# Expert phase: deeper prefetch of token-row gathers on the GpSimd queue

A Trainium2 kernel in raw Bass, reviewed for correctness before it was run.

## The reference

~~~python
import jax, jax.numpy as jnp
from jax import lax
D_MODEL = 1024
BATCH = 1
SEQ = 1024
DEPTH = 1
D_MIX = D_MODEL
FOUR_W = D_MIX // 4
FOUR_HEADS = 4
FOUR_HD = FOUR_W // FOUR_HEADS
GMLP_W = D_MIX // 4
GMLP_HEADS = 4
GMLP_HD = GMLP_W // GMLP_HEADS
GMLP_CHUNK = 128
MLSTM_W = D_MIX - FOUR_W - GMLP_W
MLSTM_HEADS = 4
MLSTM_DV = MLSTM_W // MLSTM_HEADS
MLSTM_DQK = MLSTM_DV // 2
MLSTM_QK_W = MLSTM_HEADS * MLSTM_DQK
MLSTM_CHUNK = 128
CONV_K = 3
N_GATES = 4 * MLSTM_HEADS
SPLIT_SIZES = (FOUR_W, GMLP_W, GMLP_W, 2 * MLSTM_QK_W, MLSTM_W, MLSTM_W, N_GATES)
D_IN = FOUR_W + 2 * GMLP_W + 2 * MLSTM_QK_W + 2 * MLSTM_W + N_GATES
N_EXPERTS = 128
TOP_K = 8
D_EXPERT = D_MODEL // 4
MOE_BLOCK = 128
PLE_DIM = 256
EPS = 1e-6
F_BIAS_INIT = 3.0
kernel_name = "hybrid_fourier_gmlp_mlstm_moe_encoder"
def rmsnorm(x, g):
    xf = x.astype(jnp.float32)
    y = xf * lax.rsqrt(jnp.mean(xf * xf, axis=-1, keepdims=True) + EPS)
    return (y * g.astype(jnp.float32)).astype(x.dtype)
def layernorm(x, g, b):
    xf = x.astype(jnp.float32)
    mu = jnp.mean(xf, axis=-1, keepdims=True)
    xc = xf - mu
    y = xc * lax.rsqrt(jnp.mean(xc * xc, axis=-1, keepdims=True) + EPS)
    return (y * g.astype(jnp.float32) + b.astype(jnp.float32)).astype(x.dtype)
def fourier_mixer(z, w):
    B, S, _ = z.shape
    zh = z.reshape(B, S, FOUR_HEADS, FOUR_HD).astype(jnp.float32)
    f = jnp.fft.fft2(zh, axes=(1, 3), norm="ortho").real
    y = jnp.einsum('bshd,hde->bshe', f.astype(z.dtype), w)
    return y.reshape(B, S, FOUR_W)
def gmlp_mixer(zu, zv, ln_g, ln_b, ws, bs):
    B, S, _ = zu.shape
    u = jax.nn.gelu(zu)
    v = layernorm(jax.nn.gelu(zv), ln_g, ln_b)
    nc = S // GMLP_CHUNK
    vh = v.reshape(B, nc, GMLP_CHUNK, GMLP_HEADS, GMLP_HD)
    s = jnp.einsum('hij,bcjhd->bcihd', ws, vh) + bs.T[None, None, :, :, None]
    return u * s.reshape(B, S, GMLP_W)
def short_conv(x, w):
    C = x.shape[-1]
    return lax.conv_general_dilated(
        x, w[:, None, :], window_strides=(1,),
        padding=[(CONV_K // 2, CONV_K // 2)],
        dimension_numbers=('NWC', 'WIO', 'NWC'), feature_group_count=C)
def mlstm_dir(q, k, v, li, lf):
    B, H, S, DK = q.shape
    DV = v.shape[-1]
    L = MLSTM_CHUNK
    nc = S // L
    q = q.reshape(B, H, nc, L, DK)
    k = k.reshape(B, H, nc, L, DK)
    v = v.reshape(B, H, nc, L, DV)
    li = li.reshape(B, H, nc, L)
    lf = lf.reshape(B, H, nc, L)
    b = jnp.cumsum(lf, axis=-1)
    g = b[..., -1]
    a = g[..., None] - b + li
    m_loc = jnp.max(a, axis=-1)
    w = jnp.exp(a - m_loc[..., None])
    c_loc = jnp.einsum('bhcl,bhcld,bhcle->bhcde', w, k, v)
    n_loc = jnp.einsum('bhcl,bhcld->bhcd', w, k)
    def step(carry, xs):
        c, n, m = carry
        cl, nl, ml, gl = xs
        m_new = jnp.maximum(gl + m, ml)
        a_old = jnp.exp(gl + m - m_new)
        a_new = jnp.exp(ml - m_new)
        c2 = a_old[..., None, None] * c + a_new[..., None, None] * cl
        n2 = a_old[..., None] * n + a_new[..., None] * nl
        return (c2, n2, m_new), (c, n, m)
    init = (jnp.zeros((B, H, DK, DV), jnp.float32),
            jnp.zeros((B, H, DK), jnp.float32),
            jnp.zeros((B, H), jnp.float32))
    mv = lambda t: jnp.moveaxis(t, 2, 0)
    _, (c_prev, n_prev, m_prev) = lax.scan(step, init, (mv(c_loc), mv(n_loc), mv(m_loc), mv(g)))
    c_prev = jnp.moveaxis(c_prev, 0, 2)
    n_prev = jnp.moveaxis(n_prev, 0, 2)
    m_prev = jnp.moveaxis(m_prev, 0, 2)
    lower = jnp.tril(jnp.ones((L, L), dtype=bool))
    dmat = jnp.where(lower, b[..., :, None] - b[..., None, :] + li[..., None, :], -jnp.inf)
    m_intra = jnp.max(dmat, axis=-1)
    m_inter = b + m_prev[..., None]
    m_tot = jnp.maximum(m_intra, m_inter)
    s_mat = jnp.exp(dmat - m_tot[..., None]) * jnp.einsum('bhcjd,bhcsd->bhcjs', q, k)
    inter = jnp.exp(m_inter - m_tot)
    num = (jnp.einsum('bhcjs,bhcse->bhcje', s_mat, v)
           + inter[..., None] * jnp.einsum('bhcjd,bhcde->bhcje', q, c_prev))
    den = jnp.sum(s_mat, axis=-1) + inter * jnp.einsum('bhcjd,bhcd->bhcj', q, n_prev)
    h = num / jnp.maximum(jnp.abs(den), jnp.exp(-m_tot))[..., None]
    return h.reshape(B, H, S, DV)
def mlstm_mixer(zqk, zv, zo, zg, conv_w, gate_b, norm_g):
    B, S, _ = zv.shape
    H = MLSTM_HEADS
    qk = jax.nn.silu(short_conv(zqk, conv_w)).astype(jnp.float32)
    q = qk[..., :MLSTM_QK_W].reshape(B, S, H, MLSTM_DQK).transpose(0, 2, 1, 3) * (MLSTM_DQK ** -0.5)
    k = qk[..., MLSTM_QK_W:].reshape(B, S, H, MLSTM_DQK).transpose(0, 2, 1, 3)
    v = zv.astype(jnp.float32).reshape(B, S, H, MLSTM_DV).transpose(0, 2, 1, 3)
    gts = (zg.astype(jnp.float32) + gate_b.astype(jnp.float32)).reshape(B, S, 4, H).transpose(2, 0, 3, 1)
    i_f, f_f, i_b, f_b = gts[0], gts[1], gts[2], gts[3]
    h_fwd = mlstm_dir(q, k, v, i_f, jax.nn.log_sigmoid(f_f))
    flip = lambda t: jnp.flip(t, axis=2)
    h_bwd = flip(mlstm_dir(flip(q), flip(k), flip(v), flip(i_b), flip(jax.nn.log_sigmoid(f_b))))
    o = jax.nn.sigmoid(zo.astype(jnp.float32)).reshape(B, S, H, MLSTM_DV).transpose(0, 2, 1, 3)
    h = o * (h_fwd + h_bwd)
    mu = jnp.mean(h, axis=-1, keepdims=True)
    hc = h - mu
    h = hc * lax.rsqrt(jnp.mean(hc * hc, axis=-1, keepdims=True) + EPS)
    h = h.transpose(0, 2, 1, 3) * norm_g.astype(jnp.float32).reshape(H, MLSTM_DV)
    return h.reshape(B, S, MLSTM_W).astype(zv.dtype)
def swiglu(x, wg, wu, wd):
    return (jax.nn.silu(x @ wg) * (x @ wu)) @ wd
def moe(xm, router_w, router_b, wg, wu, wd, sg, su, sd):
    B, S, D = xm.shape
    T = B * S
    xt = xm.reshape(T, D)
    scores = jax.nn.sigmoid((xt @ router_w).astype(jnp.float32))
    _, idx = lax.top_k(scores + router_b.astype(jnp.float32), TOP_K)
    sel = jnp.take_along_axis(scores, idx, axis=1)
    gates = sel / jnp.sum(sel, axis=-1, keepdims=True)
    N = T * TOP_K
    flat_e = idx.reshape(N)
    flat_tok = jnp.repeat(jnp.arange(T, dtype=jnp.int32), TOP_K)
    flat_g = gates.reshape(N)
    order = jnp.argsort(flat_e)
    se, st, sgate = flat_e[order], flat_tok[order], flat_g[order]
    counts = jnp.bincount(flat_e, length=N_EXPERTS).astype(jnp.int32)
    pcounts = ((counts + MOE_BLOCK - 1) // MOE_BLOCK) * MOE_BLOCK
    offs = jnp.cumsum(counts) - counts
    pend = jnp.cumsum(pcounts)
    poffs = pend - pcounts
    ppos = poffs[se] + (jnp.arange(N, dtype=jnp.int32) - offs[se])
    n_blk = -(-N // MOE_BLOCK) + N_EXPERTS
    P = n_blk * MOE_BLOCK
    pad_tok = jnp.zeros((P,), jnp.int32).at[ppos].set(st)
    pad_g = jnp.zeros((P,), jnp.float32).at[ppos].set(sgate)
    blk_start = jnp.arange(n_blk, dtype=jnp.int32) * MOE_BLOCK
    blk_e = jnp.minimum(jnp.searchsorted(pend, blk_start, side='right'), N_EXPERTS - 1)
    def run_block(args):
        e, tok = args
        return swiglu(xt[tok], wg[e], wu[e], wd[e])
    ys = lax.map(run_block, (blk_e, pad_tok.reshape(n_blk, MOE_BLOCK)))
    routed = jnp.zeros((T, D), xt.dtype).at[pad_tok].add(
        ys.reshape(P, D) * pad_g[:, None].astype(ys.dtype))
    out = routed + swiglu(xt, sg, su, sd)
    return out.reshape(B, S, D)
def setup_inputs(seed: int = 0) -> dict:
    key = jax.random.key(seed)
    ks = jax.random.split(key, 26)
    nrm = lambda k, shape, scale: jax.random.normal(k, shape, jnp.float32) * scale
    gain = lambda k, shape: 1.0 + nrm(k, shape, 0.02)
    H = MLSTM_HEADS
    gate_off = jnp.concatenate([jnp.zeros((H,), jnp.float32), jnp.full((H,), F_BIAS_INIT, jnp.float32),
                                jnp.zeros((H,), jnp.float32), jnp.full((H,), F_BIAS_INIT, jnp.float32)])
    return {
        "x": nrm(ks[0], (BATCH, SEQ, D_MODEL), 1.0),
        "p": nrm(ks[1], (DEPTH, BATCH, SEQ, PLE_DIM), 1.0),
        "norm1_g": gain(ks[2], (DEPTH, D_MODEL)),
        "w_in": nrm(ks[3], (DEPTH, D_MODEL, D_IN), D_MODEL ** -0.5),
        "four_w": nrm(ks[4], (DEPTH, FOUR_HEADS, FOUR_HD, FOUR_HD), FOUR_HD ** -0.5),
        "gmlp_ln_g": gain(ks[5], (DEPTH, GMLP_W)),
        "gmlp_ln_b": nrm(ks[6], (DEPTH, GMLP_W), 0.02),
        "gmlp_ws": nrm(ks[7], (DEPTH, GMLP_HEADS, GMLP_CHUNK, GMLP_CHUNK), GMLP_CHUNK ** -0.5),
        "gmlp_bs": 1.0 + nrm(ks[8], (DEPTH, GMLP_HEADS, GMLP_CHUNK), 0.1),
        "mlstm_conv_w": nrm(ks[9], (DEPTH, CONV_K, 2 * MLSTM_QK_W), CONV_K ** -0.5),
        "mlstm_gate_b": gate_off + nrm(ks[10], (DEPTH, N_GATES), 0.1),
        "mlstm_norm_g": gain(ks[11], (DEPTH, MLSTM_W)),
        "w_out": nrm(ks[12], (DEPTH, D_MIX, D_MODEL), D_MIX ** -0.5),
        "norm2_g": gain(ks[13], (DEPTH, D_MODEL)),
        "router_w": nrm(ks[14], (DEPTH, D_MODEL, N_EXPERTS), D_MODEL ** -0.5),
        "router_b": nrm(ks[15], (DEPTH, N_EXPERTS), 0.01),
        "exp_w_gate": nrm(ks[16], (DEPTH, N_EXPERTS, D_MODEL, D_EXPERT), D_MODEL ** -0.5),
        "exp_w_up": nrm(ks[17], (DEPTH, N_EXPERTS, D_MODEL, D_EXPERT), D_MODEL ** -0.5),
        "exp_w_down": nrm(ks[18], (DEPTH, N_EXPERTS, D_EXPERT, D_MODEL), D_EXPERT ** -0.5),
        "sh_w_gate": nrm(ks[19], (DEPTH, D_MODEL, D_EXPERT), D_MODEL ** -0.5),
        "sh_w_up": nrm(ks[20], (DEPTH, D_MODEL, D_EXPERT), D_MODEL ** -0.5),
        "sh_w_down": nrm(ks[21], (DEPTH, D_EXPERT, D_MODEL), D_EXPERT ** -0.5),
        "ple_w_in": nrm(ks[22], (DEPTH, PLE_DIM, D_MODEL), PLE_DIM ** -0.5),
        "ple_w_gate": nrm(ks[23], (DEPTH, D_MODEL, D_MODEL), D_MODEL ** -0.5),
        "ple_norm_g": gain(ks[24], (DEPTH, D_MODEL)),
        "final_norm_g": gain(ks[25], (D_MODEL,)),
    }
def reference(x, p, norm1_g, w_in, four_w, gmlp_ln_g, gmlp_ln_b, gmlp_ws, gmlp_bs,
              mlstm_conv_w, mlstm_gate_b, mlstm_norm_g, w_out, norm2_g, router_w, router_b,
              exp_w_gate, exp_w_up, exp_w_down, sh_w_gate, sh_w_up, sh_w_down,
              ple_w_in, ple_w_gate, ple_norm_g, final_norm_g):
    split_idx = []
    acc = 0
    for s in SPLIT_SIZES[:-1]:
        acc += s
        split_idx.append(acc)
    h = x
    for i in range(DEPTH):
        a = rmsnorm(h, norm1_g[i])
        z = a @ w_in[i]
        zf, zu, zv, zqk, zmv, zo, zg = jnp.split(z, split_idx, axis=-1)
        mix = jnp.concatenate([
            fourier_mixer(zf, four_w[i]),
            gmlp_mixer(zu, zv, gmlp_ln_g[i], gmlp_ln_b[i], gmlp_ws[i], gmlp_bs[i]),
            mlstm_mixer(zqk, zmv, zo, zg, mlstm_conv_w[i], mlstm_gate_b[i], mlstm_norm_g[i]),
        ], axis=-1)
        h = h + mix @ w_out[i]
        h = h + moe(rmsnorm(h, norm2_g[i]), router_w[i], router_b[i],
                    exp_w_gate[i], exp_w_up[i], exp_w_down[i],
                    sh_w_gate[i], sh_w_up[i], sh_w_down[i])
        e = p[i] @ ple_w_in[i]
        h = h + rmsnorm(jax.nn.sigmoid(h @ ple_w_gate[i]) * e, ple_norm_g[i])
    return rmsnorm(h, final_norm_g)
_drawn_inputs = setup_inputs
def setup_inputs(seed=0):
    import zlib
    import numpy as np
    out = dict(_drawn_inputs(seed))
    spreads = {}
    factors = {'gmlp_ln_g': 26.025,
     'gmlp_ln_b': 25.806,
     'mlstm_norm_g': 12.65,
     'ple_norm_g': 17.041,
     'final_norm_g': 7.82,
     'gmlp_bs': 5.603,
     'norm2_g': 5.484,
     'router_b': 3.792}
    for name, (base, spread) in spreads.items():
        noise = np.random.default_rng([zlib.crc32(name.encode()), seed]).standard_normal(out[name].shape)
        drawn = base * np.exp(spread * noise) if base else spread * noise
        out[name] = __import__('jax').numpy.asarray(drawn.astype(out[name].dtype))
    for name, factor in factors.items():
        out[name] = (out[name] * factor).astype(out[name].dtype)
    return out
~~~

## The kernel before

This version passed the check below.

Parts that the change does not touch are left out, as marked.

~~~python
import numpy as np
import concourse.bass as bass
from concourse import mybir
from contextlib import ExitStack
F32 = mybir.dt.float32
I32 = mybir.dt.int32
ALU = mybir.AluOpType
ACT = mybir.ActivationFunctionType
AX = mybir.AxisListType
P = 128
S, D = 1024, 1024
T = S // P
KD = D // P
FW, GW = 256, 256
H = 4
DV, DK = 128, 64
DV1 = DV + 1
NE, TOPK, DE = 128, 8, 256
PLE = 256
EPS = 1e-6
NI = 192
DUMP = P
NW = 3
NEG = -1.0e30
C_ZF, C_ZU, C_ZV, C_QK, C_MV, C_ZO, C_ZG, C_END = 0, 256, 512, 768, 1280, 1792, 2304, 2320
K_ID, K_REV, K_UP, K_REVUP, K_NEGF, K_NEGB, K_STRICT, K_ONES, K_IOTA, K_DC, K_DS, K_T128, K_PART, K_TOK, K_EPS, K_LEN = (
    0, 128, 256, 384, 512, 640, 768, 896, 1024, 1216, 1280, 1344, 1352, 1353, 1361, 1362)
def shape_constants():
# ... lines 29 to 42 left out
    c[:, K_DC:K_DC + 64] = np.tile(np.cos(ang) / 256.0, (2, 1))
    c[:, K_DS:K_DS + 64] = np.tile(-np.sin(ang) / 256.0, (2, 1))
# ... lines 45 to 57 left out
def mixers(nc, ctx, io, cst, mixT):
    def sb(name, shape, dt=F32):
        return ctx.enter_context(nc.sbuf_tensor(name, shape, dt))
    def sem(name):
        return ctx.enter_context(nc.semaphore(name))
# ... lines 63 to 109 left out
    NST = 2 * 2 * T * DV1
# ... lines 111 to 125 left out
    ps = ctx.enter_context(nc.psum_tensor("ps_mix", [P, 8, 512], F32))
# ... lines 127 to 151 left out
    UN = units()
# ... lines 153 to 162 left out
    NA_UN, ND_UN = a, d
    GATE_AFTER = {u: g for g, u in enumerate(range(1, 7), 1)}
    def tok(t):
        return slice(t * P, (t + 1) * P)
    with nc.Block() as block:
        @block.sync
        def _(sp):
# ... lines 170 to 187 left out
        @block.gpsimd
        def _(pool):
            pool.memset(bd[:, :, :, :], 0.0).then_inc(bd_zero, 1)
            pool.memset(mv[:, :, :, DV:DV1], 1.0).then_inc(ready, 1)
            pool.memset(raw[:, 0:1], 0.0).then_inc(ready, 1)
            pool.memset(raw[:, S + 1:S + 2], 0.0).then_inc(ready, 1)
        @block.scalar
        def _(act):
# ... lines 196 to 269 left out
        def _(v):
# ... lines 271 to 335 left out
            def evacuate(u):
# ... lines 337 to 339 left out
                if kind == "qk":
# ... lines 341 to 344 left out
                    link(v.tensor_copy(raw[:, 1 + hf * 512:513 + hf * 512], src))
                    v.sem_inc(zev_dve, 1)
                    if hf == 1:
                        link(v.tensor_scalar(qkT[:, c, :], raw[:, 0:S], cw[:, c, 0:1], None, ALU.mult))
# ... lines 349 to 376 left out
            for c in range(T):
                for dr in range(2):
# ... lines 379 to 394 left out
                    for q in range(2):
                        link(v.tensor_scalar(tmp[:, 0:DV1], ps[:, 6 + m % 2, q * DV1:q * DV1 + DV1],
                                             ao[:, 1, q, dr * 8 + c:dr * 8 + c + 1], None, ALU.mult))
                        link(v.scalar_tensor_tensor(st[:, q, dr, c + 1, :], st[:, q, dr, c, :],
                                                    ao[:, 0, q, dr * 8 + c:dr * 8 + c + 1], tmp[:, 0:DV1], ALU.mult, ALU.add))
                    v.sem_inc(st_done, 1)
            for m in range(2 * T):
                t, dr = m // 2, m % 2
# ... lines 403 to 426 left out
                if dr == 0:
                    link(v.tensor_tensor(hv, pn[:, :, :, 0:DV], rb, ALU.mult))
                    v.sem_inc(hs_done, 1)
                    continue
                tv = tmp[:, :].rearrange("p (q e n) -> p e q n", q=2, e=2)
                link(v.tensor_tensor(tv, pn[:, :, :, 0:DV], rb, ALU.mult))
                v.sem_inc(hs_done, 1)
                t4 = tmp[:, :].rearrange("p (h n) -> p h n", h=H)
                link(v.tensor_tensor(hm[:, :, :], hm[:, :, :], t4, ALU.add))
# ... lines 436 to 438 left out
                link(v.tensor_tensor(zo[:, t, :, :], zo[:, t, :, :], st4[:, 0, :, None].to_broadcast([P, H, DV]), ALU.subtract))
                v.sem_inc(hc_done, 1)
                v.wait_ge(hq_done, t + 1)
                link(v.tensor_reduce(vs[:, 4 * t:4 * t + 4], t4, AX.X, ALU.add))
                v.sem_inc(vs_done, 1)
            v.wait_ge(sd_done, 2)
            link(v.reciprocal(rv[:, :], rv[:, :]))
# ... lines 446 to 632 left out
def route(nc, ctx, io, cst, mixT, tab):
    def sb(name, shape, dt=F32):
        return ctx.enter_context(nc.sbuf_tensor(name, shape, dt))
    def sem(name):
        return ctx.enter_context(nc.semaphore(name))
# ... lines 638 to 657 left out
    M, G, V = sb("M", [P, T, NE]), sb("G", [P, T, NE]), sb("V", [P, T, NE])
# ... lines 659 to 666 left out
    R = sb("R", [P, NE])
    ind = sb("ind", [P, NI])
    ind2 = sb("ind2", [P, NE])
    A = sb("A", [P, 2, P])
    B = sb("B", [P, 2, 2 * NI])
# ... lines 672 to 675 left out
    ps = ctx.enter_context(nc.psum_tensor("ps_route", [P, 8, 512], F32))
# ... lines 677 to 687 left out
    def tok(t):
        return slice(t * P, (t + 1) * P)
    with nc.Block() as block:
        @block.sync
        def _(sp):
# ... lines 693 to 742 left out
        def _(v):
# ... lines 744 to 787 left out
            link(v.tensor_copy(bo[:, :], ps[:, 7, 4:6]))
            link(v.tensor_tensor(ec[:, 0:1], bo[:, 0:1], nba[:, 0:1], ALU.add))
            link(v.tensor_scalar(ec[:, 1:2], bo[:, 0:1], float(P), 1.0, ALU.mult, ALU.add))
            v.tensor_scalar(R[:, :], ident, ec[:, 1:2], None, ALU.mult).then_inc(cols_done, 1)
            link(v.tensor_scalar(t43[:, 0:42], iota[:, 1:43], float(NW), bo[:, 1:2], ALU.mult, ALU.is_le))
            link(v.tensor_reduce(ec[:, 2:3], t43[:, 0:42], AX.X, ALU.add))
            link(v.scalar_tensor_tensor(ec[:, 3:4], ec[:, 2:3], -float(NW), bo[:, 1:2], ALU.mult, ALU.add))
            link(v.tensor_scalar(ec[:, 4:5], ec[:, 2:3], 48.0, 48.0, ALU.mult, ALU.add))
            link(v.tensor_scalar(ec[:, 5:6], bo[:, 0:1], 1.0, None, ALU.add))
            link(v.tensor_scalar(e0[:, :], iota, bo[:, 0:1], None, ALU.is_ge))
            link(v.scalar_tensor_tensor(ind[:, :], iota, ec[:, 0:1], e0[:, :], ALU.is_lt, ALU.mult))
            v.tensor_scalar(ind2[:, :], iota[:, 0:NE], bo[:, 1:2], nba[:, 1:2], ALU.is_equal, ALU.mult).then_inc(cols_done, 1)
            v.wait_ge(v_pe, 1)
            link(v.tensor_tensor(V[:, :, :].rearrange("p t n -> p (t n)"), ps[:, 4:6, :].rearrange("p a n -> p (a n)"),
                                 M[:, :, :].rearrange("p t n -> p (t n)"), ALU.mult))
            v.sem_inc(v_done, 1)
            for t in range(T):
                link(v.max(V8[:, t * 8:t * 8 + 8], V[:, t, :]))
            v.wait_ge(rows_pe, 1)
            v.tensor_copy(tab["item"][0:1, 0:NI, :], ps[0:1, 7, 8:8 + 2 * NI].rearrange("p (a n) -> p n a", a=2)).then_inc(rows_ev, 1)
            v.tensor_copy(tab["expert"][0:1, 0:NE], ps[0:1, 6, 0:NE]).then_inc(rows_ev, 1)
            link(v.memset(tab["free"][0:1, 0:NW], 1))
            v.tensor_copy(tab["free"][0:1, NW:NE], ps[0:1, 6, NE + NW - 2:2 * NE - 2]).then_inc(rows_ev, 1)
            v.tensor_copy(tab["totals"][0:1, :], ps[0:1, 6, 2 * NE:2 * NE + 2]).then_inc(rows_ev, 1)
            link(v.tensor_scalar(V8[:, :], V8[:, :], 1.0, None, ALU.subtract))
            link(v.tensor_copy(it32[:, :], V8[:, :]))
            link(v.tensor_scalar(it32[:, :], it32[:, :], 7, None, ALU.arith_shift_right))
            link(v.tensor_copy(itf[:, :], it32[:, :]))
            link(v.scalar_tensor_tensor(pf8[:, :], itf[:, :], -float(P), V8[:, :], ALU.mult, ALU.add))
            link(v.tensor_scalar(V8[:, :], V8[:, :], 1.0, None, ALU.add))
            for t in range(T):
                for k in range(8):
                    c = t * 8 + k
                    link(v.scalar_tensor_tensor(e0[:, 0:NE], V[:, t, :], V8[:, c:c + 1], G[:, t, :], ALU.is_equal, ALU.mult, accum_out=g8[:, c:c + 1]))
                    if c >= 2:
                        v.wait_ge(ab_used, c - 1)
                    v.tensor_scalar(A[:, c % 2, :], iota[:, 0:P], pf8[:, c:c + 1], None, ALU.is_equal).then_inc(ab_done, 1)
                    v.tensor_scalar(B[:, c % 2, 0:NI], iota, itf[:, c:c + 1], cst[:, K_TOK + t:K_TOK + t + 1], ALU.is_equal, ALU.mult).then_inc(ab_done, 1)
                    v.tensor_scalar(B[:, c % 2, NI:2 * NI], iota, itf[:, c:c + 1], g8[:, c:c + 1], ALU.is_equal, ALU.mult).then_inc(ab_done, 1)
                v.wait_ge(sg_done, t + 1)
                if t:
                    v.wait_ge(ht_pe, t)
                v.tensor_tensor(hx[:, :], sg[:, :], ps[:, t % 2, DE:2 * DE], ALU.mult).then_inc(hx_done, 1)
                v.wait_ge(dn_pe, t + 1)
                v.tensor_tensor(hh[:, t, :], ps[:, 4:6, :].rearrange("p a n -> p (a n)"), hh[:, t, :], ALU.add).then_inc(acc_in, 1)
            v.wait_ge(ab_used, 64)
            link(v.tensor_scalar(e0[:, :], ps[:, 3, 0:NI], 0.0, None, ALU.is_equal))
            link(v.scalar_tensor_tensor(e0[:, :], e0[:, :], cst[:, K_PART:K_PART + 1], ps[:, 3, 0:NI], ALU.mult, ALU.add))
            link(v.tensor_scalar(e0[:, :], e0[:, :], float(S), None, ALU.add))
            link(v.tensor_copy(tab["token"][:, 0:NI], e0[:, :]))
            link(v.tensor_copy(tab["gate"][:, 0:NI], ps[:, 3, NI:2 * NI]))
            v.wait_ge(rows_ev, 4)
        @block.tensor
        def _(pe):
            mm = nc.tensor.matmul
            def transposes(t):
                pe.wait_ge(xm_done, t + 1)
                for b in range(2):
                    if t:
                        pe.wait_ge(xt_ev, 2 * (t - 1) + b + 1)
                    for k in range(4 * b, 4 * b + 4):
                        i = nc.tensor.transpose(ps[:, 4 + b, (k % 4) * P:(k % 4 + 1) * P], xm[:, t % 2, k * P:(k + 1) * P], ident)
                    i.then_inc(xt_pe, 1)
            def router(t):
                pe.wait_ge(xt_ev, 2 * (t + 1))
                if t >= 2:
                    pe.wait_ge(ex_done, t - 1)
                for k in range(KD):
                    i = mm(ps[:, 6 + t % 2, 0:NE], xmT[:, k, tok(t)], rw[:, k, :], start=k == 0, stop=k == KD - 1)
                i.then_inc(lg_pe, 1)
            pe.wait_ge(ld_w, 32)
            for t in range(T):
                if t >= 2:
                    pe.wait_ge(h_done, t - 1)
                for nh in range(2):
                    for k in range(KD):
                        i = mm(ps[:, 2 * (t % 2) + nh, :], mixT[:, k, tok(t)], wo[:, k, nh * 512:nh * 512 + 512], start=k == 0, stop=k == KD - 1)
                i.then_inc(h_pe, 1)
                if t >= 1:
                    if t == 1:
                        pe.wait_ge(ld_s, 48)
                    transposes(t - 1)
                if t >= 2:
                    router(t - 2)
            transposes(T - 1)
            router(T - 2)
            router(T - 1)
            pe.wait_ge(ex_done, T)
            for t in range(T):
                pe.wait_ge(m_done, t + 1)
                i = mm(ps[:, 7, 0:1], M[:, t, :], ones[:, 0:1], start=t == 0, stop=t == T - 1)
            i.then_inc(cnt_pe, 1)
            def shared_up(t):
                if t == 0:
                    pe.wait_ge(ld_sh, 48)
                    pe.wait_ge(h_done, T)
                if t >= 2:
                    pe.wait_ge(hx_done, t - 1)
                for k in range(KD):
                    i = mm(ps[:, t % 2, :], xmT[:, k, tok(t)], sgu[:, k, :], start=k == 0, stop=k == KD - 1)
                i.then_inc(gu_pe, 1)
            pe.wait_ge(nba_done, 1)
            i = mm(ps[:, 7, 4:6], strict, nba[:, :], start=True, stop=True)
            i.then_inc(bo_pe, 1)
            shared_up(0)
            pe.wait_ge(cols_done, 1)
            for t in range(T):
                dst = ps[:, 4 + t // 4, (t % 4) * NE:(t % 4 + 1) * NE]
                mm(dst, strict, M[:, t, :], start=True, stop=False)
                for t2 in range(t):
                    mm(dst, ones, M[:, t2, :], start=False, stop=False)
                i = mm(dst, ones, R[:, :], start=False, stop=True)
            i.then_inc(v_pe, 1)
            pe.wait_ge(cols_done, 2)
            mm(ps[0:1, 7, 8:8 + NI], ec[:, 3:4], ind[:, :], start=True, stop=True)
            mm(ps[0:1, 7, 8 + NI:8 + 2 * NI], ec[:, 4:5], ind[:, :], start=True, stop=True)
            mm(ps[0:1, 6, 0:NE], cst[:, K_PART:K_PART + 1], ind2[:, :], start=True, stop=True)
            mm(ps[0:1, 6, NE:2 * NE], ec[:, 5:6], ind2[:, :], start=True, stop=True)
            mm(ps[0:1, 6, 2 * NE:2 * NE + 1], nba[:, 0:1], ones[:, 0:1], start=True, stop=True)
            i = mm(ps[0:1, 6, 2 * NE + 1:2 * NE + 2], nba[:, 1:2], ones[:, 0:1], start=True, stop=True)
            i.then_inc(rows_pe, 1)
            for t in range(T):
                for k in range(8):
                    c = t * 8 + k
                    pe.wait_ge(ab_done, 3 * (c + 1))
                    mm(ps[:, 3, 0:2 * NI], A[:, c % 2, :], B[:, c % 2, :], start=c == 0, stop=c == 63).then_inc(ab_used, 1)
                pe.wait_ge(hx_done, t + 1)
                if t + 1 < T:
                    shared_up(t + 1)
                if t:
                    pe.wait_ge(ht_ev, t)
                for j in range(2):
                    i = nc.tensor.transpose(ps[:, 2, j * P:(j + 1) * P], hx[:, j * P:(j + 1) * P], ident)
                i.then_inc(ht_pe, 1)
                pe.wait_ge(ht_ev, t + 1)
                pe.wait_ge(acc_in, t) if t else pe.wait_ge(v_done, 1)
                for nh in range(2):
                    for j in range(2):
                        i = mm(ps[:, 4 + nh, :], hT[:, j, :], sd[:, j, nh * 512:nh * 512 + 512], start=j == 0, stop=j == 1)
                i.then_inc(dn_pe, 1)
def experts(nc, ctx, io, cst, tab, fin):
    def sb(name, shape, dt=F32):
        return ctx.enter_context(nc.sbuf_tensor(name, shape, dt))
    def sem(name):
        return ctx.enter_context(nc.semaphore(name))
    ident = cst[:, K_ID:K_ID + P]
    WG, WU, WD, WL = 0, KD * DE, 2 * KD * DE, 3 * KD * DE
    W = sb("W", [P, NW * WL])
    xg = sb("xg", [P, 2, D])
    xT = sb("xT", [P, 2, KD, P])
    sg = sb("sg3", [P, 2, P])
    hx = sb("hx3", [P, 2, P])
    hT = sb("hT3", [P, 2, P])
    y = sb("y", [P, 2, D])
    ig = sb("ig", [P, 2], I32)
    isc = sb("isc", [P, 2], I32)
    ps = ctx.enter_context(nc.psum_tensor("ps_exp", [P, 8, 512], F32))
    GU, HB, XB, YB = 0, 2, 4, 6
    w_in = [sem(f"w_in{s}") for s in range(NW)]
    xg_in = [sem(f"xg_in{s}") for s in range(2)]
    xg_used = sem("xg_used")
    xT_act, xT_dve = sem("xT_act"), sem("xT_dve")
    gu_done, sg_done, hx_done, hT_pe, hT_done = (sem(n) for n in ("gu_done", "sg_done3", "hx_done3", "hT_pe", "hT_done"))
    y_pe, y_act, y_dve = sem("y_pe"), sem("y_act"), sem("y_dve")
    added = sem("added")
    idx_c, idx_seen, x_zero = sem("idx_c"), sem("idx_seen"), sem("x_zero")
    IT = tab["item"]
    with nc.Block() as block:
        @block.sync
        def _(sp):
            n_act = sp.value_load(tab["totals"][0:1, 1:2], min_val=0, max_val=NE)
            wsrc = [io[k].rearrange("a e (p c) n -> p (a e) (c n)", c=KD) for k in ("exp_w_gate", "exp_w_up")]
            wdn = io["exp_w_down"].rearrange("a e (j p) n -> p (a e) j n", p=P)
            with sp.Fori(0, 43) as r:
                for s in range(NW):
                    n = r * NW + s
                    with sp.If(n < n_act):
                        e = sp.value_load(tab["expert"][0:1, bass.ds(n, 1)], min_val=0, max_val=NE - 1)
                        free = sp.value_load(tab["free"][0:1, bass.ds(n, 1)], min_val=1, max_val=NI)
                        sp.wait_ge(y_pe, free)
                        for src, o in ((wsrc[0], WG), (wsrc[1], WU)):
                            sp.dma_start(W[:, s * WL + o:s * WL + o + KD * DE], src[:, bass.ds(e, 1), :].rearrange("p a n -> p (a n)")).then_inc(w_in[s], 16)
                        sp.dma_start(W[:, s * WL + WD:(s + 1) * WL].rearrange("p (j n) -> p j n", j=2),
                                     wdn[:, bass.ds(e, 1), :, :].rearrange("p a j n -> p (a j) n")).then_inc(w_in[s], 16)
        @block.gpsimd
        def _(pool):
            n_items = pool.value_load(tab["totals"][0:1, 0:1], min_val=1, max_val=NI - 1)
            pool.memset(xg[:, :, :], 0.0).then_inc(x_zero, 1)
            pool.wait_ge(x_zero, 1)
            for o in (S, S + DUMP // 2):
                pool.dma_start(io["acc"][o:o + DUMP // 2, :], xg[0:DUMP // 2, 0, :]).then_inc(added, 16)
            pool.wait_ge(added, 32)
            def gather(i, s, waited):
                pool.tensor_copy(ig[:, s:s + 1], tab["token"][:, bass.ds(i, 1)]).then_inc(idx_c, 1)
                pool.wait_ge(idx_c, waited)
                pool.sem_inc(idx_seen, 1)
                pool.indirect_dma_start(out=xg[:, s, :], out_offset=None, in_=io["xm"],
                                        in_offset=bass.IndirectOffsetOnAxis(ap=ig[:, s:s + 1], axis=0),
                                        bounds_check=S - 1, oob_is_err=False).then_inc(xg_in[s], 16)
            gather(0, 0, 1)
            with pool.Fori(0, NI // 2) as r:
                for s in range(2):
                    i = r * 2 + s
                    with pool.If(i + 1 < n_items):
                        pool.wait_ge(xg_used, i + 1)
                        gather(i + 1, 1 - s, 2 * i + 2)
                    with pool.Else():
                        pool.sem_inc(idx_c, 1)
                    with pool.If(i < n_items):
                        pool.wait_ge(y_act, i + 2)
                        pool.wait_ge(y_dve, i + 2)
                        pool.wait_ge(added, 16 * i + 32)
                        pool.tensor_copy(isc[:, s:s + 1], tab["token"][:, bass.ds(i, 1)]).then_inc(idx_c, 1)
                        pool.wait_ge(idx_c, 2 * i + 3)
                        pool.sem_inc(idx_seen, 1)
                        pool.indirect_dma_start(out=io["acc"], out_offset=bass.IndirectOffsetOnAxis(ap=isc[:, s:s + 1], axis=0),
                                                in_=y[:, s, :], in_offset=None, compute_op=ALU.add).then_inc(added, 16)
                    pool.nop()
            pool.wait_ge(added, 16 * n_items + 32)
        @block.scalar
        def _(act):
            n_items = act.value_load(tab["totals"][0:1, 0:1], min_val=1, max_val=NI - 1)
            def x_half(i, s):
                act.wait_ge(xg_used, i + 2)
                act.activation(xT[:, s, 0:4, :].rearrange("p k n -> p (k n)"), ps[:, XB, :], ACT.Copy).then_inc(xT_act, 1)
            act.dma_start(fin["wg"][:, :, :], io["ple_w_gate"].rearrange("a (k p) n -> p (a k) n", p=P)).then_inc(fin["in"], 16)
            act.dma_start(fin["wi"][:, :, :], io["ple_w_in"].rearrange("a (j p) n -> p (a j) n", p=P)).then_inc(fin["in"], 16)
            act.dma_start(fin["gains"][:, 0, :], io["ple_norm_g"].to_broadcast([P, D])).then_inc(fin["in"], 16)
            act.dma_start(fin["gains"][:, 1, :], io["final_norm_g"].rearrange("(a n) -> a n", a=1).to_broadcast([P, D])).then_inc(fin["in"], 16)
            act.sem_inc(y_act, 1)
            x_half(0, 0)
            with act.Fori(0, NI // 2) as r:
                for s in range(2):
                    i = r * 2 + s
                    with act.If(i < n_items):
                        for j in range(2):
                            act.wait_ge(gu_done, 2 * i + j + 1)
                            act.activation(sg[:, j, :], ps[:, GU + j, 0:P], ACT.Silu).then_inc(sg_done, 1)
                        with act.If(i + 1 < n_items):
                            x_half(i + 1, 1 - s)
                        act.wait_ge(y_pe, i + 2)
                        act.wait_ge(added, 16 * i + 16)
                        act.activation(y[:, s, 0:512], ps[:, YB, :], ACT.Copy, scale=tab["gate"][:, bass.ds(i, 1)]).then_inc(y_act, 1)
                    act.nop()
        @block.vector
        def _(v):
            n_items = v.value_load(tab["totals"][0:1, 0:1], min_val=1, max_val=NI - 1)
            def x_half(i, s):
                v.wait_ge(xg_used, i + 2)
                v.tensor_copy(xT[:, s, 4:8, :].rearrange("p k n -> p (k n)"), ps[:, XB + 1, :]).then_inc(xT_dve, 1)
            v.sem_inc(y_dve, 1)
            x_half(0, 0)
            with v.Fori(0, NI // 2) as r:
                for s in range(2):
                    i = r * 2 + s
                    with v.If(i < n_items):
                        for j in range(2):
                            v.wait_ge(sg_done, 2 * i + j + 1)
                            v.tensor_tensor(hx[:, j, :], sg[:, j, :], ps[:, GU + j, P:2 * P], ALU.mult).then_inc(hx_done, 1)
                        with v.If(i + 1 < n_items):
                            x_half(i + 1, 1 - s)
                        for j in range(2):
                            v.wait_ge(hT_pe, 2 * i + j + 1)
                            v.tensor_copy(hT[:, j, :], ps[:, HB + j, 0:P]).then_inc(hT_done, 1)
                        v.wait_ge(y_pe, i + 2)
                        v.wait_ge(added, 16 * i + 16)
                        v.tensor_scalar(y[:, s, 512:D], ps[:, YB + 1, :], tab["gate"][:, bass.ds(i, 1)], None, ALU.mult).then_inc(y_dve, 1)
                    v.nop()
        @block.tensor
        def _(pe):
            mm = nc.tensor.matmul
            pe.sem_inc(y_pe, 1)
            pe.sem_inc(xg_used, 1)
            n_items = pe.value_load(tab["totals"][0:1, 0:1], min_val=1, max_val=NI - 1)
            def x_transposes(s):
                for k in range(KD):
                    last = nc.tensor.transpose(ps[:, XB + k // 4, (k % 4) * P:(k % 4 + 1) * P],
                                               xg[:, s, :].rearrange("p (q k) -> p k q", k=KD)[:, k, :], ident)
                last.then_inc(xg_used, 1)
            pe.wait_ge(xg_in[0], 16)
            x_transposes(0)
            with pe.Fori(0, NI // 2) as r:
                for s in range(2):
                    i = r * 2 + s
                    with pe.If(i < n_items):
                        slot = pe.value_load(IT[0:1, bass.ds(i, 1), 0:1], min_val=0, max_val=NW - 1)
                        landed = pe.value_load(IT[0:1, bass.ds(i, 1), 1:2], min_val=48, max_val=48 * 43)
                        with pe.If(slot < 1):
                            pe.wait_ge(w_in[0], landed)
                        with pe.Else():
                            with pe.If(slot < 2):
                                pe.wait_ge(w_in[1], landed)
                            with pe.Else():
                                pe.wait_ge(w_in[2], landed)
                            pe.nop()
                        base = pe.snap(slot * WL)
                        pe.wait_ge(xT_act, i + 1)
                        pe.wait_ge(xT_dve, i + 1)
                        for j in range(2):
                            for k in range(KD):
                                rhs = two_columns(W, base + (k * DE + j * P), KD * DE)
                                last = mm(ps[:, GU + j, 0:2 * P].rearrange("p (a n) -> p a n", a=2), xT[:, s, k, :], rhs, start=k == 0, stop=k == KD - 1)
                            last.then_inc(gu_done, 1)
                        with pe.If(i + 1 < n_items):
                            pe.wait_ge(xg_in[1 - s], 16 * (r + 1) + 16 * s)
                            x_transposes(1 - s)
                        for j in range(2):
                            pe.wait_ge(hx_done, 2 * i + j + 1)
                            nc.tensor.transpose(ps[:, HB + j, 0:P], hx[:, j, :], ident).then_inc(hT_pe, 1)
                        pe.wait_ge(hT_done, 2 * i + 2)
                        pe.wait_ge(y_act, i + 1)
                        pe.wait_ge(y_dve, i + 1)
                        for nh in range(2):
                            for j in range(2):
                                last = mm(ps[:, YB + nh, :], hT[:, j, :], W[:, bass.ds(base + (WD + j * D + nh * 512), 512)], start=j == 0, stop=j == 1)
                        last.then_inc(y_pe, 1)
                    pe.nop()
def two_columns(W, at, step):
    return W[:, bass.ds(at, 2 * step)].rearrange("p (a n) -> p a n", a=2)[:, :, 0:P]
def finish(nc, ctx, io, cst, fin, out):
    def sb(name, shape, dt=F32):
        return ctx.enter_context(nc.sbuf_tensor(name, shape, dt))
    def sem(name):
        return ctx.enter_context(nc.semaphore(name))
    ident = cst[:, K_ID:K_ID + P]
    h2 = sb("h2", [P, 2, D])
    pt = sb("pt", [P, 2, PLE])
    hT, pT = sb("h2T", [P, 2, KD, P]), sb("pT", [P, 2, 2, P])
    gate = sb("gate4", [P, 2, D])
    r, scratch, o = sb("r4", [P, D]), sb("scratch4", [P, D]), sb("o4", [P, 2, D])
    sq = sb("sq4", [P, 2 * T])
    ps = ctx.enter_context(nc.psum_tensor("ps_fin", [P, 8, 512], F32))
    h_in = [sem(f"f_in{i}") for i in range(2)]
    t_pe, t_act, t_dve, g_pe, sg_done, r_done, sq_done, sd_done, chain, h3_done, o_done = (
        sem("f_" + n) for n in ("t_pe", "t_act", "t_dve", "g_pe", "sg", "r", "sq", "sd", "chain", "h3", "o"))
    stored = [sem(f"f_st{i}") for i in range(2)]
    def tok(t):
        return slice(t * P, (t + 1) * P)
    with nc.Block() as block:
        @block.sync
        def _(sp):
            for t in range(T):
                if t >= 2:
                    sp.wait_ge(h3_done, t - 1)
                sp.dma_start(h2[:, t % 2, :], io["acc"][tok(t), :]).then_inc(h_in[t % 2], 16)
                sp.dma_start(pt[:, t % 2, :], io["p"][0, 0, tok(t), :]).then_inc(h_in[t % 2], 16)
                if t >= 1:
                    sp.wait_ge(o_done, t)
                    sp.dma_start(out[0, tok(t - 1), :], o[:, (t - 1) % 2, :]).then_inc(stored[(t - 1) % 2], 16)
            sp.wait_ge(o_done, T)
            sp.dma_start(out[0, tok(T - 1), :], o[:, (T - 1) % 2, :]).then_inc(stored[(T - 1) % 2], 16)
            for b in range(2):
                sp.wait_ge(stored[b], 16 * (T // 2))
        @block.scalar
        def _(act):
            act.wait_ge(fin["in"], 64)
            for t in range(T):
                act.wait_ge(t_pe, t + 1)
                if t >= 2:
                    act.wait_ge(g_pe, t - 1)
                act.activation(hT[:, t % 2, 0:4, :].rearrange("p k n -> p (k n)"), ps[:, 0, :], ACT.Copy).then_inc(t_act, 1)
                act.activation(pT[:, t % 2, :, :].rearrange("p k n -> p (k n)"), ps[:, 2, 0:PLE], ACT.Copy).then_inc(t_act, 1)
                act.wait_ge(g_pe, t + 1)
                for nh in range(2):
                    act.activation(gate[:, t % 2, nh * 512:nh * 512 + 512], ps[:, 4 + nh, :], ACT.Sigmoid).then_inc(sg_done, 1)
                for j in range(2):
                    act.wait_ge(r_done, 2 * t + j + 1)
                    act.activation(scratch[:, :], r[:, :], ACT.Square, accum_out=sq[:, 2 * t + j:2 * t + j + 1]).then_inc(sq_done, 1)
                    act.wait_ge(sq_done, 2 * t + j + 1)
                    act.activation(sq[:, 2 * t + j:2 * t + j + 1], sq[:, 2 * t + j:2 * t + j + 1], ACT.Sqrt,
                                   bias=cst[:, K_EPS:K_EPS + 1], scale=1.0 / D).then_inc(sd_done, 1)
        @block.vector
        def _(v):
            n = [0]
            def link(i):
                n[0] += 1
                i.then_inc(chain, 1)
                v.wait_ge(chain, n[0])
            v.wait_ge(fin["in"], 64)
            for t in range(T):
                v.wait_ge(t_pe, t + 1)
                if t >= 2:
                    v.wait_ge(g_pe, t - 1)
                v.tensor_copy(hT[:, t % 2, 4:8, :].rearrange("p k n -> p (k n)"), ps[:, 1, :]).then_inc(t_dve, 1)
                v.wait_ge(sg_done, 2 * t + 2)
                v.tensor_tensor(r[:, :], ps[:, 6:8, :].rearrange("p a n -> p (a n)"), gate[:, t % 2, :], ALU.mult).then_inc(r_done, 1)
                v.wait_ge(sd_done, 2 * t + 1)
                a = sq[:, 2 * t:2 * t + 1]
                link(v.reciprocal(a, a))
                link(v.scalar_tensor_tensor(r[:, :], r[:, :], a, fin["gains"][:, 0, :], ALU.mult, ALU.mult))
                link(v.tensor_tensor(r[:, :], r[:, :], h2[:, t % 2, :], ALU.add))
                v.sem_inc(h3_done, 1)
                v.sem_inc(r_done, 1)
                v.wait_ge(sd_done, 2 * t + 2)
                a = sq[:, 2 * t + 1:2 * t + 2]
                link(v.reciprocal(a, a))
                if t >= 2:
                    v.wait_ge(stored[t % 2], 16 * (t // 2))
                link(v.scalar_tensor_tensor(o[:, t % 2, :], r[:, :], a, fin["gains"][:, 1, :], ALU.mult, ALU.mult))
                v.sem_inc(o_done, 1)
        @block.tensor
        def _(pe):
            mm = nc.tensor.matmul
            def transposes(t):
                pe.wait_ge(h_in[t % 2], 32 * (t // 2 + 1))
                if t:
                    pe.wait_ge(t_act, 2 * t)
                    pe.wait_ge(t_dve, t)
                for k in range(KD):
                    nc.tensor.transpose(ps[:, k // 4, (k % 4) * P:(k % 4 + 1) * P], h2[:, t % 2, k * P:(k + 1) * P], ident)
                for j in range(2):
                    i = nc.tensor.transpose(ps[:, 2, j * P:(j + 1) * P], pt[:, t % 2, j * P:(j + 1) * P], ident)
                i.then_inc(t_pe, 1)
            pe.wait_ge(fin["in"], 64)
# ... lines 1202 to 1216 left out
def build(nc, io, out):
    io["xm"] = nc.dram_tensor("xm_rows", (S, D), F32, kind="Internal").ap()
    io["acc"] = nc.dram_tensor("acc_rows", (S + DUMP, D), F32, kind="Internal").ap()
    with ExitStack() as ctx:
        def sb(name, shape, dt=F32):
            return ctx.enter_context(nc.sbuf_tensor(name, shape, dt))
# ... lines 1223 to 1226 left out
        with ExitStack() as c:
            mixT = c.enter_context(nc.sbuf_tensor("mixT", [P, KD, S], F32))
            with ExitStack() as c2:
                mixers(nc, c2, io, cst, mixT)
            with ExitStack() as c2:
                route(nc, c2, io, cst, mixT, tab)
        fin = {"wg": sb("ple_gate", [P, KD, D]), "wi": sb("ple_in", [P, 2, D]), "gains": sb("gains", [P, 2, D]),
               "in": ctx.enter_context(nc.semaphore("fin_in"))}
        with ExitStack() as c:
            experts(nc, c, io, cst, tab, fin)
        with ExitStack() as c:
            finish(nc, c, io, cst, fin, out)
INPUTS = ("x", "p", "norm1_g", "w_in", "four_w", "gmlp_ln_g", "gmlp_ln_b", "gmlp_ws", "gmlp_bs", "mlstm_conv_w",
          "mlstm_gate_b", "mlstm_norm_g", "w_out", "norm2_g", "router_w", "router_b", "exp_w_gate", "exp_w_up",
          "exp_w_down", "sh_w_gate", "sh_w_up", "sh_w_down", "ple_w_in", "ple_w_gate", "ple_norm_g", "final_norm_g")
def kernel(**inputs):
# ... lines 1243 to 1248 left out
    io = {k[3:]: nc.dram_tensor(k, a.shape, mybir.dt.from_np(a.dtype), kind="ExternalInput").ap() for k, a in arrays.items()}
    out = nc.dram_tensor("out", (1, S, D), F32, kind="ExternalOutput").ap()
# ... lines 1251 to 1254 left out
~~~

## The change

The expert phase gathers the token rows of each work item into one of two `xg` slots. The change moves that gather one item earlier: items 0 and 1 are gathered before the loop, and trip `i` gathers item `i + 2` into slot `s` as soon as item `i` has been transposed out of it. The gather then has a whole item's compute to hide behind. The counts on `idx_c` and `xg_used` are shifted to match.

~~~diff
--- before.py
+++ after.py
@@ -984,22 +984,26 @@
                 pool.indirect_dma_start(out=xg[:, s, :], out_offset=None, in_=io["xm"],
                                         in_offset=bass.IndirectOffsetOnAxis(ap=ig[:, s:s + 1], axis=0),
                                         bounds_check=S - 1, oob_is_err=False).then_inc(xg_in[s], 16)
             gather(0, 0, 1)
+            with pool.If(n_items > 1):
+                gather(1, 1, 2)
+            with pool.Else():
+                pool.sem_inc(idx_c, 1)
             with pool.Fori(0, NI // 2) as r:
                 for s in range(2):
                     i = r * 2 + s
-                    with pool.If(i + 1 < n_items):
-                        pool.wait_ge(xg_used, i + 1)
-                        gather(i + 1, 1 - s, 2 * i + 2)
+                    with pool.If(i + 2 < n_items):
+                        pool.wait_ge(xg_used, i + 2)
+                        gather(i + 2, s, 2 * i + 3)
                     with pool.Else():
                         pool.sem_inc(idx_c, 1)
                     with pool.If(i < n_items):
                         pool.wait_ge(y_act, i + 2)
                         pool.wait_ge(y_dve, i + 2)
                         pool.wait_ge(added, 16 * i + 32)
                         pool.tensor_copy(isc[:, s:s + 1], tab["token"][:, bass.ds(i, 1)]).then_inc(idx_c, 1)
-                        pool.wait_ge(idx_c, 2 * i + 3)
+                        pool.wait_ge(idx_c, 2 * i + 4)
                         pool.sem_inc(idx_seen, 1)
                         pool.indirect_dma_start(out=io["acc"], out_offset=bass.IndirectOffsetOnAxis(ap=isc[:, s:s + 1], axis=0),
                                                 in_=y[:, s, :], in_offset=None, compute_op=ALU.add).then_inc(added, 16)
                     pool.nop()
~~~

## The check

The check is the build for the chip, then a run in the instruction-level simulator with its race detector on. The run must end, and the outputs must be finite and agree with the reference within bounds. The ways it can end:

A. it passes
B. a data race: two accesses to the same memory (SBUF, PSUM or DRAM) that nothing orders, a PSUM bank conflict among them
C. a semaphore race: a wait that different increments can meet, or an increment or clear that is not ordered with a wait and can change what the wait sees
D. deadlock or hang: instructions wait on each other for ever, whether the build finds the cycle, the simulator stops, or the run times out
E. NaN or inf turns up in an output or on the way
F. wrong values: finite, but they differ from the reference by more than the check allows
G. a read of memory that was never written or still holds another tile's data, or an access out of bounds
H. the build refuses the kernel: no space, an operand or instruction that the hardware rules do not allow, or a check of the builder such as low-precision accumulation
I. the chip stops the program with an error

## The review, before the run

Only the GpSimd stream of `experts` changes. The other engines keep their counts, so every shifted number must agree with them.

**`xg` slots.** PE starts with `pe.sem_inc(xg_used, 1)`, and the last transpose of item j raises `xg_used` to j+2. The new gather of item i+2 overwrites slot i%2, last read by the transposes of item i. It waits `pool.wait_ge(xg_used, i + 2)`, which is exactly item i's count. The old wait of i+1 would have been one short here, and it was changed. The early `gather(1, 1, 2)` writes slot 1, touched before only by the memset behind `x_zero`. The zeroing DMAs read slot 0 and are waited by `added >= 32`. Rows skipped by the bounds check keep finite old data or zeros.

**`ig` columns.** Column s is rewritten for item i+2 while the DMA of item i may have been reading it. That DMA raised `xg_in[s]`, PE waited on it before transposing, and GpSimd waited on `xg_used`. The reuse is ordered.

**`xg_in`.** Each slot has its own semaphore. For s=0, item 2r+1 is gather r+1 on slot 1, and PE waits `16 * (r + 1)`. For s=1, item 2r+2 is gather r+2 on slot 0, and PE waits `16 * (r + 1) + 16`. A slot's next gather starts only after PE has passed the previous wait. Two gathers in flight therefore never share a semaphore, which is the hazard the Trainium skill's "DMA: Bandwidth & Descriptors" describes.

**`idx_c`.** The prologue leaves 2 on either branch. Trip i starts at 2i+2. The gather or the Else makes it 2i+3, matching `gather(i + 2, s, 2 * i + 3)`. The scatter copy makes it 2i+4, matching its wait. With n_items=1 the counts are 1, 2, 3, 4 and the scatter waits for 4. Trips with i >= n_items take only the Else and wait on nothing. Each copy is waited before the next increment, so no other increment can satisfy its wait.

**Scatter side.** `isc`, `y` and `acc` still rest on `added >= 16*i+32` and on `added >= 16*i+16` in ScalarE and VectorE. Both are unchanged.

**Deadlock.** GpSimd now blocks at trip i until item i is transposed, before scattering item i. PE transposes item i inside its trip i-1, needing `xg_in` of item i (issued two GpSimd trips earlier, or in the prologue) and the end of trip i-2. That end needs `y` of item i-3 evacuated, which needs scatters only through item i-5. Weight loads wait on `y_pe` alone. No cycle exists.

**DMA depth.** Before the change, trip i could hold scatter i-1 and gather i+1 in flight. Now it can hold scatter i-1, gather i+1 and gather i+2. The depth grows from two to three, so descriptor pressure grows by one gather.

**Bounds.** This place deserves the least trust. `tab["token"][:, bass.ds(i, 1)]` inside `gather` is now built with i+2. With r at most 95 and s=1, that reaches column 193, against 192 before. At run time the If and `max_val=NI - 1` keep the index at or below 190, so no real access leaves the table. A builder that checks the unguarded range would need NI+2 columns, and the table's definition is not shown. Writes such as `tab["token"][:, 0:NI]` and `tab["gate"][:, 0:NI]`, beside the full slice `tab["totals"][0:1, :]`, suggest the tables are wider than NI. That suggests slack but does not prove it.

**Builder forms.** `n_items > 1` is a new comparison direction, and the prologue's If/Else is followed directly by `Fori`. Both look ordinary.

**Numerics.** The same rows reach the same items, and the scatters stay serialised in the same order, so the result is unchanged.

Chances: A 79%, B 3%, C 2%, D 2%, E 1%, F 1%, G 2%, H 9%, I 1%.

Forecast: A

## The result

The version passed the check.

## Which parts matter

Each of these was run through the same check:

- the change without its part at lines 988 to 988 (from `with pool.Fori(0, NI // 2) as r:`) of the kernel before: deadlocked ("DeadlockException: Deadlock detected! / simulate(): machine quiescent with 23 timeline(s) still parked — deadlock: /   core 0 I-4402: parked on SemWait { wait: SyncWait { sync_type: semaphore, id: 226, ant_name: Some("idx_c"), wait_mode: sem_ge_reg, wait_value: None, wait_reg: Some("Pool_tmp_4399") }, receive_overhead_ns: 8 }")
- the change without its part at lines 991 to 993 (from `with pool.If(i + 1 < n_items):`) of the kernel before: failed with a data race ("RaceCondition: Single-core race (core 0) / WRITE(ig) without proper synchronization with prior op READ(ig) that updates xg_in1 to 16, but this WRITE only waited on xg_in1 >= 0. / Prior Instruction I-4387 :  PL DMACopy out=[dt.float32@xg_set+1024:[[2048, 128], [1, 1024]]] in=[dt.float32@xm_rows_set:[[1024, 1024], [1, 1024]], dt.int32@ig_set+1:[[2, 128], [1, 1]], R[Pool_val_1023_4385]] queue=qPoolDynamic mode=Copy oob_is_err=False cce_op=AluOpType.bypass single_packet=False ant_dge_precooked=False  update:S[xg_in1]+=16")
- the change without its part at lines 1001 to 1001 (from `pool.wait_ge(idx_c, 2 * i + 3)`) of the kernel before: failed with a data race ("RaceCondition: Single-core race (core 0) / READ(isc) without proper synchronization with prior op WRITE(isc) which is Pool instruction #18, but this READ is only synchronized with Pool instructions through #16. / Prior Instruction I-4429 :  PL TensorCopy out=[dt.int32@isc_set:[[2, 128], [1, 1]]] in=[dt.int32@tab_token_set:R[Pool_tmp_4432][[200, 128], [1, 1]]]  update:S[idx_c]++1")

## Why

The change moves the gather pipeline from one item ahead to two. Four things had to move together: the items gathered before the loop, the item and slot named in the loop, the `xg_used` wait and the `idx_c` waits. The passing run and the three part-removed runs fit that count.

**`idx_c`.** Only the GpSimd stream raises this semaphore in the code shown. `gather(0, 0, 1)` leaves 1. `gather(1, 1, 2)`, or the Else with `pool.sem_inc(idx_c, 1)`, leaves 2. While items remain, trip `i` therefore starts at 2i+2. The loop gather or its Else makes 2i+3, and the scatter's index copy makes 2i+4, which is what `pool.wait_ge(idx_c, 2 * i + 4)` asks for.

Run one leaves out the new prologue block. In code order the missing increment stood before the loop and the waiter stands inside it. Counted out for trip 0, if a third item exists, the gather's copy raises `idx_c` from 1 to 2 and the gather waits for 3. If there is only one item, the Else gives 2, the copy gives 3, and the scatter waits for 4. Every later increment of `idx_c` lies behind that wait in the same stream, so GpSimd waits on itself. The tool reports a stream parked on `idx_c` with a register wait value; it does not say which of the two waits it is.

Run three keeps the old scatter wait of 2i+3. The loop gather or its Else has already brought the count there, so the wait passes before the copy into `isc` is done. The scatter then reads `isc` unordered, and the tool reports exactly that read against that write.

**`ig` and `xg` slots.** The loop gather of item `i + 2` rewrites `ig[:, s:s + 1]` and `xg[:, s, :]`. Both were last used for item `i`. PE waits on `xg_in` for that gather, transposes, and only then raises `xg_used` to i+2. Hence `pool.wait_ge(xg_used, i + 2)` orders both reuses.

Run two keeps the old loop gather behind the new prologue. In trip 0 it gathers item 1 again into slot 1. Its wait of `xg_used` at 1 is met by PE's initial `pe.sem_inc(xg_used, 1)`. The prologue's DMA into slot 1 may still be reading `ig` column 1, and the tool names that read with `xg_in1`. This run reverted item, slot, wait and count together. Keeping only the old `i + 1` in the `xg_used` wait was not run. By the count it would let item 2 be gathered into slot 0 before item 0 is transposed.

**Table width.** The unguarded index reaches 191 + 2 = 193. The message of run three prints the token read as `[[200, 128], [1, 1]]`. The Trainium skill's SBUF page says that dim 0 of an operand must step exactly one row of its tensor, so a row of `tab["token"]` holds 200 elements and 193 fits. At run time the If and `max_val=NI - 1` hold the gathered index to 190.

**Scatter order.** `added >= 16 * i + 32` still serialises the scatters and frees the `isc` column. The change leaves that wait alone.

**Not settled.** Whether the extra lead saves any time was not run. The actual value of `n_items` is not shown. The router picks 8 experts for each of 1024 tokens and an item holds at most 128 rows, so there are at least 64 items and the check took the prologue's first branch. The branch for a single item rests on the count alone.

## On a chip

The pass does not show that descriptor generation on the Pool queue keeps up on a chip with two gathers and a scatter outstanding: the Trainium skill's "Debugging Trainium Hangs" lists too many descriptors for the Pool carveout as a cause of hangs. By the count in the code the depth is two before and three after, and no chip run is shown.

## The review in hindsight

The forecast was right. The step that decided it was the count of `idx_c`: "Trip i starts at 2i+2. The gather or the Else makes it 2i+3", with the scatter copy making 2i+4. Two of the part-removed runs break exactly that chain, one by a missing increment and one by a wait that is one too low.

The `xg_used` step was also sound. It tied both `xg` and `ig` reuse to PE's transposes, and run two failed on `ig` once the loop gather was put back.

The largest doubt went to the width of `tab["token"]`, whose definition is left out above. The guess of slack was correct: the later tool text shows a row of 200 against a highest index of 193.

One small weakness remains. "Both look ordinary" passed over `n_items > 1` and the new Else form by appearance; the kernel as printed uses only `<` in its If conditions. The build accepted it, but the sentence closed nothing.

## What to carry to other kernels

When a prefetch is made one step deeper on a counting semaphore, recount from the prologue: the extra increment before the loop, the Else that keeps the count level on the other branch, and every wait on that semaphore inside the loop must agree. A missing increment can park the stream on itself, and a wait left one too low can be met by an earlier increment and become a data race. Check small index buffers as well as the data slots, because a DMA still in flight may be reading the indices that the next gather rewrites.
